# A change to a kernel

A Trainium2 kernel in raw Bass. Each change is traced through the code before it is run; then its result is given, and at the end why.

## The inputs

From the reference program:

~~~python
D_MODEL = 1024
BATCH = 1
SEQ = 1024
DEPTH = 1
DEC_BATCH = 8
DEC_SEQ = 1
PAST_LEN = 8192
PAGE_SIZE = 128
LRU_W = D_MODEL
LRU_HEADS = 16
LRU_BLOCK = LRU_W // LRU_HEADS
LRU_C = 8.0
CONV_W = 4
SSD_INNER = D_MODEL
SSD_HEADS = 16
SSD_HEAD_DIM = SSD_INNER // SSD_HEADS
SSD_GROUPS = 2
SSD_STATE = 128
SSD_CHUNK = 128
SSD_CONV_DIM = SSD_INNER + 2 * SSD_GROUPS * SSD_STATE
MIX_W = LRU_W + SSD_INNER
IN_COLS = 2 * LRU_W + SSD_INNER + SSD_CONV_DIM + SSD_HEADS
SPLITS = (LRU_W, 2 * LRU_W, 2 * LRU_W + SSD_INNER, 2 * LRU_W + SSD_INNER + SSD_CONV_DIM)
N_EXPERT_GROUPS = 4
EXPERTS_PER_GROUP = 8
N_EXPERTS = N_EXPERT_GROUPS * EXPERTS_PER_GROUP
TOP_K = 2
D_FF_EXPERT = D_MODEL // 2
MOE_BLOCK = 128
N_MOD = 6
LN_EPS = 1e-5
RMS_EPS = 1e-6
kernel_name = 'hymba_rglru_ssd_hmoe_step'
~~~

The reference program's inputs, by name, type and shape:

~~~text
x_prompt: float32 [1, 1024, 1024]
x_sample: float32 [8, 1, 1024]
c_prompt: float32 [1, 1024]
c_sample: float32 [8, 1024]
state_lru_conv: float32 [1, 8, 3, 1024]
state_lru_h: float32 [1, 8, 1024]
state_ssd_conv: float32 [1, 8, 3, 1536]
state_ssd: float32 [1, 8, 16, 64, 128]
w_ada: float32 [1, 1024, 6144]
b_ada: float32 [1, 6144]
w_in: float32 [1, 1024, 4624]
lru_conv_w: float32 [1, 4, 1024]
lru_conv_b: float32 [1, 1024]
lru_wa: float32 [1, 16, 64, 64]
lru_ba: float32 [1, 16, 64]
lru_wx: float32 [1, 16, 64, 64]
lru_bx: float32 [1, 16, 64]
lru_lambda: float32 [1, 1024]
lru_norm_g: float32 [1, 1024]
ssd_conv_w: float32 [1, 4, 1536]
ssd_conv_b: float32 [1, 1536]
ssd_dt_bias: float32 [1, 16]
ssd_a_log: float32 [1, 16]
ssd_d: float32 [1, 16]
ssd_norm_g: float32 [1, 1024]
w_out: float32 [1, 2048, 1024]
ln1_g: float32 [1, 1024]
ln1_b: float32 [1, 1024]
w_rg: float32 [1, 1024, 4]
b_rg: float32 [1, 4]
w_re: float32 [1, 1024, 32]
b_re: float32 [1, 32]
w_gate: float32 [1, 32, 1024, 512]
w_up: float32 [1, 32, 1024, 512]
w_down: float32 [1, 32, 512, 1024]
ln2_g: float32 [1, 1024]
ln2_b: float32 [1, 1024]
~~~

## The kernel

This version passes the check below. Parts that the changes do not touch are left out, as marked.

~~~python
from contextlib import ExitStack
import numpy as np
import concourse.bass as bass
from concourse import mybir
F32 = mybir.dt.float32
F32R = mybir.dt.float32r
I32 = mybir.dt.int32
U32 = mybir.dt.uint32
ALU = mybir.AluOpType
ACT = mybir.ActivationFunctionType
AX = mybir.AxisListType
P = 128
D = 1024
KT = D // P
SEQ = 1024
NT = SEQ // P
DEC = 8
CONV = 4
HEADS = 16
# ... lines 20 to 29 left out
CAP = 32
NOV = 64
# ... lines 32 to 37 stand in the diff
RMS_EPS = 1e-6
LRU_C = 8.0
class Chain:
    def __init__(self, eng, sem, base=0):
        self.eng, self.sem, self.base, self.n = eng, sem, base, 0
# ... lines 43 to 46 left out
def build_step(nc, x_prompt, x_sample, c_prompt, c_sample, state_lru_conv, state_lru_h, state_ssd_conv,
# ... lines 48 to 55 left out
    def dram(name, shape, dt=F32):
        return nc.dram_tensor(name, shape, dt, kind="Internal").ap()
    with ctx:
        NTT = NT + 1
        NBLK = NE + NOV + 8
        NO_TOKEN = 4096
        QW = P // CAP
# ... lines 63 to 69 stand in the diff
        xp1_d = dram("xp1_d", [SEQ + DEC, D])
        v_d = dram("v_d", [SEQ + DEC, D])
        f_d = dram("f_d", [2 * (SEQ + DEC), D])
# ... lines 73 to 76 left out
        yS = sb("yS", [P, 2 * KT, DEC])
# ... lines 78 to 87 left out
        PS = ctx.enter_context(nc.psum_tensor("PS", [P, 8, 512], F32))
        WORDS, SPLIT = 47640, 23936
        BIG = 2 * KT * TE + 4 * D
        upper_scope = ExitStack()
        upper = sb("upper", [P, WORDS - SPLIT], scope=upper_scope)
# ... lines 93 to 96 left out
        wo_scope.close()
        ring_scope = ExitStack()
# ... lines 99 to 105 stand in the diff
        wdts = sb("wdts", [P, 2, KT, HEADS], F32R, scope=first)
        sb("upper_end", [P, WORDS - SPLIT - BIG - 2 * KT * HEADS], scope=first)
        arena = sb("arena", [P, SPLIT], scope=first)
        exd = sb("exd", [P, KT, 2 * DEC], scope=first)
        Dch = sb("Dch", [P, KT], scope=first)
        def at(off, *dims, parts=P, base=None):
            n = int(np.prod(dims))
            a = base
            if base is None:
                a, off = (arena, off) if off < SPLIT else (upper, off - SPLIT)
            assert off + n <= a.shape[1], (off, dims)
            v = a[0:parts, off:off + n]
            if len(dims) == 2:
                v = v.rearrange("p (a b) -> p a b", a=dims[0])
            if len(dims) == 3:
                v = v.rearrange("p (a b c) -> p a b c", a=dims[0], b=dims[1])
            assert len(dims) < 4
            return v
# ... lines 124 to 129 left out
        dtr = sb("dtr", [P, 8, NT + 1, HEADS], scope=first)
        DT, DTA, ACS, TOT, CD, DXW = [dtr[:, i, :, :] for i in range(6)]
        wdt = sb("wdt", [P, KT, HEADS], scope=first)
        dtb = sb("dtb", [P, 2, HEADS], scope=first)
        Dh = sb("Dh", [HEADS, 1], scope=first)
# ... lines 135 to 141 stand in the diff
        pair = [[at(23936 + 8448 * s + 2112 * c, KT, 256) for s in range(2)] for c in range(4)]
        late = [at(8448 + 2048 * b, 2048) for b in range(2)]
        xt = [at(A0 + 1024 * t, D) for t in range(NT)]
        xt.append(at(22912, D, parts=DEC))
        cin, cs = [at(1024 * i, D, parts=9) for i in range(2)]
        prow = at(8448, D, parts=42)
# ... lines 148 to 151 left out
        xb2 = [at(A0 + 1060 * b, 1060) for b in range(2)]
        cacc = [at(16840 + TE * b, TE) for b in range(2)]
        cth = [at(18952 + TE * b, TE) for b in range(2)]
        xo = [at(21064 + TE * b, TE) for b in range(2)]
        xlc, gl, thr, thi, la, lt, yl = [at(TE * i, TE) for i in range(7)]
        la2 = yl
        xst = at(7 * TE, KT, P)
        SEG, ER = [at(A0 + 2048 * i, HEADS, P) for i in range(2)]
        zst, ysC, xw, xdt = [at(18816 + 1024 * i, KT, P) for i in range(4)]
        S = [at(12672 + 1024 * i, KT, P) for i in range(2)]
# ... lines 162 to 164 left out
        xbl = bada4[:, :, :].rearrange("p a n -> p (a n)")[:, 0:1060]
        wraw = [at(40832 + 2048 * b + 1024, KT, P) for b in range(2)]
        dcT = at(A0 + 520, 2 * DEC, parts=HEADS)
# ... lines 168 to 171 left out
        bcsb = at(0, 4, DEC * P)
        NS = 6
# ... lines 174 to 180 stand in the diff
        itmp = at(47400, NBLK).bitcast(I32)
        dtT = [at(o, 512, parts=HEADS) for o in (23176, 47128)]
        tokid = at(46208, NTT).bitcast(I32)
        in_first = []
        def sem(name):
            s = nc.alloc_semaphore(name)
            in_first.append(s)
            return s
# ... lines 189 to 224 left out
        uh_ready = sem("uh_ready")
        ul_ready = sem("ul_ready")
# ... lines 227 to 229 left out
        px_copied = [sem(f"px_copied{b}") for b in range(2)]
# ... lines 231 to 234 left out
        xo_stored = [sem(f"xo_stored{b}") for b in range(2)]
        cur_ready = [sem(f"cur_ready{b}") for b in range(2)]
        s0_loaded = [sem(f"s0_loaded{i}") for i in range(NS)]
        sn_stored = [sem(f"sn_stored{i}") for i in range(NS)]
        bcs_loaded = sem("bcs_loaded")
        xS_loaded = sem("xS_loaded")
        zS_loaded = sem("zS_loaded")
# ... lines 242 to 244 left out
        yr_ready = sem("yr_ready")
        ys_copied = sem("ys_copied")
        bcr_stored = sem("bcr_stored")
        acs_stored = sem("acs_stored")
# ... lines 249 to 254 left out
        xst_loaded = sem("xst_loaded")
        ysc_ready = sem("ysc_ready")
# ... lines 257 to 265 left out
        state_ready = sem("state_ready")
# ... lines 267 to 272 stand in the diff
        r_mm = sem("r_mm")
# ... lines 274 to 279 left out
        yl_ready = sem("yl_ready")
# ... lines 281 to 285 left out
        vector_once = sem("vector_once")
        (CS_READY, CT_READY, PT_READY, LAM_READY, DTE_IN, DTA_READY,
         DC_READY, BCR_READY, DCH_READY, EX_READY, ACS_COPIED, DXE_IN, ACST_READY) = \
            (1, 2, 4, 5, 6, 7, 8, 9, 10, 11, 13, 14, 15)
        scalar_once = sem("scalar_once")
# ... lines 291 to 298 stand in the diff
            @block.sync
            def _(sp):
# ... lines 301 to 310 left out
                def load_pair(c):
                    for s in range(2):
                        sp.dma_start(pair[c][s], wada_t[:, :, s * D + 256 * c:s * D + 256 * (c + 1)])\
# ... lines 314 to 325 left out
                sp.dma_start(dtb[:, 0, :], ssd_dt_bias[0:1, :].to_broadcast([P, HEADS])).then_inc(small_loaded, 16)
                sp.dma_start(dtb[:, 1, :], ssd_a_log[0:1, :].to_broadcast([P, HEADS])).then_inc(small_loaded, 16)
                sp.dma_start(wdt[:, :, :], win_t[:, :, COL_DT:COL_DT + HEADS]).then_inc(small_loaded, 16)
# ... lines 329 to 348 left out
                for j in range(NT):
# ... lines 350 to 353 left out
                    sp.wait_ge(acs_stored, 16)
# ... lines 355 to 370 stand in the diff
                        sp.wait_ge(i_mm, j)
# ... lines 372 to 394 left out
            def _(gp):
                step = Chain(gp, gc)
                step(gp.memset(ident[:, :], 0.0))
                gp.affine_select(out=ident[:, :], in_=ident[:, :], compare_op=ALU.not_equal, fill=1.0, base=0,
                                 pattern=[[-1, P]], channel_multiplier=1).then_inc(gpsimd_once, 1)
# ... lines 400 to 422 left out
                gp.affine_select(out=tri[:, :], in_=ones[:, :], compare_op=ALU.is_ge, fill=0.0, base=0,
                                 pattern=[[1, P]], channel_multiplier=-1).then_inc(gpsimd_once, 1)
# ... lines 425 to 427 left out
                gp.affine_select(out=EX, in_=EX, compare_op=ALU.is_ge, fill=0.0, base=HD - 1,
                                 pattern=[[-P, KT], [-1, P]], channel_multiplier=HD).then_inc(gpsimd_once, 1)
# ... lines 430 to 434 left out
                step(gp.affine_select(out=tokv[:, :], in_=tokv[:, :], compare_op=ALU.is_ge, fill=0.0,
                                      base=SEQ + DEC - 1, pattern=[[-P, NTT]], channel_multiplier=-1))
                step(gp.tensor_copy(tokS[:, 0, :], tokv[:, :]))
                step(gp.tensor_scalar(tokS[:, 1, :], tokv[:, :], float(QW * (SEQ + DEC)), None, ALU.add))
                step(gp.affine_select(out=tokS[:, 1, :], in_=tokS[:, 1, :], compare_op=ALU.is_ge, fill=0.0,
                                      base=SEQ + DEC - 1, pattern=[[-P, NTT]], channel_multiplier=-1))
# ... lines 441 to 448 stand in the diff
                with gp.Fori(0, 4) as i:
                    for b in range(2):
                        gp.wait_ge(xo_ready[b], i + 1)
                        gp.dma_start(x_d[bass.ds(i * 2 + b, 1), :, :].rearrange("a p t -> (a p) t"),
                                     xo[b]).then_inc(xo_stored[b], 16)
                        gp.wait_ge(xo_stored[b], i * 16 + 16)
                        gp.sem_inc(pool_gate, 1)
                s_in = state_ssd[0].rearrange("b (k h) p n -> k (h p) b n", h=2)
                s_out = sample_ssd[0].rearrange("b (k h) p n -> k (h p) b n", h=2)
# ... lines 458 to 464 stand in the diff
                    gp.dma_start(s0[k % NS], s_in[k]).then_inc(s0_loaded[k % NS], 16)
                def sn_out(k):
                    gp.wait_ge(yr_ready, k + 1)
                    gp.dma_start(s_out[k], s0[k % NS]).then_inc(sn_stored[k % NS], 16)
# ... lines 469 to 472 left out
                gp.dma_start(xS, x_d[:, :, SEQ:TE].rearrange("k p t -> p k t")).then_inc(xS_loaded, 16)
# ... lines 474 to 485 left out
                gp.tensor_tensor(xdS, xS[:, :, CONV - 1:4 * DEC:CONV], exd[:, :, 0:DEC], ALU.mult).then_inc(xdS_ready, 1)
                for k in range(3, NS):
# ... lines 488 to 495 left out
                z_out(4)
# ... lines 497 to 512 stand in the diff
                gp.memset(S[0], 0.0).then_inc(gpsimd_once, 1)
                gp.memset(BDa, 0.0).then_inc(gpsimd_once, 1)
                gp.memset(BDx, 0.0).then_inc(gpsimd_once, 1)
                step(gp.tensor_tensor(xdS, xS[:, :, CONV - 1:4 * DEC:CONV],
                                      Dch[:, :].unsqueeze(2).to_broadcast([P, KT, DEC]), ALU.mult))
# ... lines 518 to 524 stand in the diff
                        .then_inc(ysc_stored, 16)
                    gp.wait_ge(yl_ready, j + 1)
                    gp.dma_start(y_d[j], yl[:, 0:SEQ]).then_inc(yl_stored, 16)
                gp.wait_ge(ysc_stored, NT * 16)
# ... lines 529 to 534 stand in the diff
                for t in range(1, NT, 2):
                    act.dma_start(xt[t], x_prompt[0, t * P:(t + 1) * P, :]).then_inc(xt_loaded[t], 16)
                act.wait_ge(c_loaded, 32)
                act.activation(cs, cin, ACT.Tanh, scale=0.5).then_inc(scalar_once, 1)
                def xnT_out(t):
                    act.wait_ge(xnT_mm, t + 1)
                    act.activation(uT[:, :, t * P:(t + 1) * P],
                                   PS[:, 2 * (t % 2):2 * (t % 2) + 2, :].rearrange("p a (k t) -> p (a k) t", t=P),
                                   ACT.Copy).then_inc(xnT_ready, 1)
                act.wait_ge(c_zeroed, 2)
                for t in range(NT + 1):
                    rows = P if t < NT else DEC
                    act.wait_ge(var_ready, t + 1)
                    act.activation(lnst[0:rows, t % 2, 14:15], lnst[0:rows, t % 2, 13:14], ACT.Sqrt,
                                   bias=eps[0:rows, :]).then_inc(std_ready, 1)
# ... lines 550 to 553 left out
                act.activation(sm[:, 1, 0:8], sm[:, 0, 0:8], ACT.Exp, scale=-1.0).then_inc(scalar_once, 1)
                def conv_tile(b, r, t):
# ... lines 556 to 568 stand in the diff
                    act.activation(cso[:, bass.ds(t + KT, 1), 3:27].rearrange("p a (r k) -> p (a r) k", k=3),
                                   rows[:, :, 1:4], ACT.Copy).then_inc(al, 1)
# ... lines 571 to 573 left out
                    act.activation(cth[b], cacc[b], ACT.Tanh).then_inc(cth_ready[b], 1)
                def w_high(b, r, raw=None):
                    act.wait_ge(w_loaded[b], r * 16 + 16)
                    act.wait_ge(proj_mm[b], r)
                    act.activation(wss[b][:, 0, :, :], wsl[b] if raw is None else raw, ACT.Copy).then_inc(wh_ready[b], 1)
                w_high(0, 0)
                for k in range(KT):
# ... lines 581 to 584 left out
                    act.activation(us[:, 0, k, :], uT[:, k, :], ACT.Copy).then_inc(uh_ready, 1)
                act.wait_ge(small_loaded, 64)
                act.activation(wdts[:, 0, :, :], wdt[:, :, :], ACT.Copy).then_inc(uh_ready, 1)
# ... lines 588 to 594 stand in the diff
                        w_high(b, i + 1)
                        conv_tile(b, i, i * 2 + b)
                act.wait_ge(tensor_once, DTP_MM)
                act.wait_ge(mod_stored, 128)
                for a in range(2):
                    act.activation(dtT[a], PS[0:HEADS, 6 + a, :], ACT.Copy).then_inc(scalar_once, 1)
# ... lines 601 to 609 left out
                def s_decay(k):
                    act.wait_ge(vector_once, EX_READY)
                    act.wait_ge(s0_loaded[k % NS], 16 * (k // NS) + 16)
                    for n in range(DEC):
                        ins = act.activation(s0[k % NS][:, n, :], s0[k % NS][:, n, :], ACT.Copy,
# ... lines 615 to 639 left out
                for j in range(NT):
# ... lines 641 to 647 left out
                    act.activation(Btok, PS[:, 7, 0:2 * P].rearrange("p (g n) -> p g n", g=2), ACT.Copy)\
                        .then_inc(btok_ready, 1)
                    act.wait_ge(proj_mm[0], j + 11)
# ... lines 651 to 662 stand in the diff
                        .then_inc(al, 1)
                    act.wait_ge(seg_ready, j + 1)
                    act.activation(SEG, SEG, ACT.Exp).then_inc(segx_ready, 1)
                    if j + 1 < NT:
                        w_high(0, 11 + j, wraw[0])
# ... lines 668 to 678 stand in the diff
                                   bias=PT1[:, j, 5:6]).then_inc(thr_ready, 1)
                    act.wait_ge(thr_ready, j + 1)
                    act.activation(lt, thr, ACT.Tanh, scale=spl[:, j, 0:1], bias=spl[:, j, 0:1]).then_inc(lt_ready, 1)
                    act.activation(la, thr, ACT.Exp, scale=spl[:, j, 1:2], bias=spl[:, j, 1:2]).then_inc(la_ready, 1)
                    act.wait_ge(la_ready, j + 1)
                    if j > 0:
                        act.wait_ge(yl_stored, j * 16)
                        act.wait_ge(ys_copied, j)
                    act.activation(la2, la, ACT.Square).then_inc(la2_ready, 1)
                    act.wait_ge(i_mm, j + 1)
                    act.activation(thi.rearrange("p (a t) -> p a t", a=3), copy3(3), ACT.Tanh, scale=0.5,
# ... lines 690 to 695 left out
                act.activation(co.rearrange("p (a n) -> p a n", a=5), PS[0:27, 0:5, :], ACT.Copy).then_inc(scalar_once, 1)
                act.wait_ge(tensor_once, SO_MM)
                act.activation(So, PS[:, 6:8, :].rearrange("p a (k n) -> p (a k) n", n=P), ACT.Copy).then_inc(scalar_once, 1)
                act.wait_ge(tensor_once, HO_MM)
                act.activation(ho.rearrange("p (a n) -> p a n", a=2), PS[0:9, 0:2, :], ACT.Copy).then_inc(scalar_once, 1)
            @block.tensor
            def _(pe):
                pe.wait_ge(gpsimd_once, IDENT_MADE)
# ... lines 704 to 707 left out
                pe.wait_ge(vector_once, CT_READY)
# ... lines 709 to 720 left out
                def ada_pair(c):
# ... lines 722 to 724 left out
                    for k in range(KT):
                        for g in range(4):
                            mm = pe.matmul(PS[32 * g:32 * g + 32, 6 + c % 2, 0:P], cT[:, k, :],
                                           pair[c][g // 2][:, k, P * (g % 2):P * (g % 2) + P],
# ... lines 729 to 754 left out
                def project_split(b, w_round, by_slice=False, half_way=None):
                    pe.wait_ge(wh_ready[b], w_round + 1)
                    pe.wait_ge(wl_ready[b], w_round + 1)
                    for k in range(KT):
# ... lines 759 to 762 left out
                        if by_slice:
                            pe.wait_ge(uh_ready, k + 1)
# ... lines 765 to 771 stand in the diff
                for t in range(KT):
                    if t > 1:
                        pe.wait_ge(px_copied[t % 2], t // 2)
# ... lines 775 to 780 left out
                with pe.Fori(4, 6) as i:
                    for b in range(2):
                        pe.wait_ge(px_copied[b], i)
# ... lines 784 to 787 left out
                for s in range(2):
                    for k in range(KT):
                        for i, j in PARTS:
                            mm = pe.matmul(PS[0:HEADS, 6 + s, :], wdts[:, i, k, :], us[:, j, k, 512 * s:512 * s + 512],
# ... lines 792 to 796 left out
                pe.wait_ge(gpsimd_once, EX_MADE)
# ... lines 798 to 801 left out
                for t in range(NT):
# ... lines 803 to 809 stand in the diff
                project_split(1, 6)
                pe.wait_ge(scalar_once, CDS_READY)
                pe.transpose(PS[0:HEADS, 7, 392:392 + DEC], DT[0:DEC, NT, :], ident[0:DEC, 0:DEC])
                pe.transpose(PS[0:HEADS, 7, 392 + DEC:392 + 2 * DEC], CD[0:DEC, NT, :], ident[0:DEC, 0:DEC])\
                    .then_inc(tensor_once, 1)
                for i in range(4):
                    mm = pe.transpose(PS[0:DEC, 6, P * i:P * (i + 1)], BC[:, i, S0:TE:CONV], ident[:, :])
# ... lines 817 to 830 left out
                pe.wait_ge(gpsimd_once, TRI_MADE)
# ... lines 832 to 839 left out
                def chunk_products(j):
                    part = slice(j * P, (j + 1) * P)
                    if j > 0:
                        pe.wait_ge(ysc_ready, j)
# ... lines 844 to 850 left out
                for j in range(NT):
# ... lines 852 to 854 left out
                    pe.wait_ge(xst_loaded, j * 16 + 16)
                    pe.wait_ge(cbm_ready, j + 1)
                    pe.wait_ge(btok_ready, j + 1)
                    for k in range(KT):
                        mm = pe.transpose(PS[:, 6 + k // 4, P * (k % 4):P * (k % 4) + P], xst[:, k, :], ident[:, :])
# ... lines 860 to 872 left out
                    pe.wait_ge(xl_copied, j + 1)
                    for a in range(3):
                        mm = pe.matmul(PS[:, a, 0:CH], BDa, xlc[:, a * CH:(a + 1) * CH], start=True, stop=True)
# ... lines 876 to 878 left out
                    for h in range(HEADS):
# ... lines 880 to 889 left out
                    for a in range(3):
                        mm = pe.matmul(PS[:, 3 + a, 0:CH], BDx, xlc[:, a * CH:(a + 1) * CH], start=True, stop=True)
                    mm.then_inc(i_mm, 1)
                pe.wait_ge(ysc_ready, NT)
# ... lines 894 to 902 left out
                pe.wait_ge(yl_ready, NT)
# ... lines 904 to 907 left out
            def _(ve):
# ... lines 909 to 932 left out
                def x_stats(t, rows):
                    q, d = slice(0, rows), t % 2
# ... lines 935 to 939 left out
                def x_norm(t, rows):
                    q, d = slice(0, rows), t % 2
# ... lines 942 to 953 left out
                def w_low(b, r, raw=None):
                    ve.wait_ge(wh_ready[b], r + 1)
                    ve.tensor_tensor(wss[b][:, 1, :, :], wsl[b] if raw is None else raw, wss[b][:, 0, :, :],
# ... lines 957 to 967 left out
                step(ve.tensor_scalar(badaP[64:128, :, :], badaP[64:128, :, :], 1.0, None, ALU.add))
# ... lines 969 to 976 stand in the diff
                    ve.wait_ge(ss_mm, c + 1)
                    ve.tensor_copy(ssT[:, :, 2 * c:2 * c + 2, :],
# ... lines 979 to 985 stand in the diff
                        if k == 2 * c:
                            step(ve.tensor_tensor(rows, rows, ssT[:, 1, 2 * c:2 * c + 2, 1:9], ALU.mult))
                            ve.tensor_tensor(rows, rows, ssT[:, 0, 2 * c:2 * c + 2, 1:9], ALU.add).then_inc(sample_ready, 1)
                def u_low(k):
                    ve.wait_ge(uh_ready, k + 1)
                    ve.tensor_tensor(us[:, 1, k, :], uT[:, k, :], us[:, 0, k, :], ALU.subtract).then_inc(ul_ready, 1)
# ... lines 992 to 1006 left out
                def conv(out, row, cur, st, done):
                    st(ve.tensor_scalar(out, row[:, 0:TE], cur[:, 0:1], cur[:, 4:5], ALU.mult, ALU.add))
                    for k in (1, 2):
                        st(ve.scalar_tensor_tensor(out=out, in0=row[:, k:k + TE], scalar=cur[:, k:k + 1], in1=out,
                                                   op0=ALU.mult, op1=ALU.add))
                    ve.scalar_tensor_tensor(out=out, in0=row[:, 3:3 + TE], scalar=cur[:, 3:4], in1=out,
                                            op0=ALU.mult, op1=ALU.add).then_inc(done, 1)
                def conv_tile(b, r, t, out):
# ... lines 1015 to 1019 left out
                    conv(cacc[b], xb2[b], cur2[b], Chain(ve, vl, t * 3), conv_done[b])
                    ve.wait_ge(conv_done[b], r + 1)
                    ve.wait_ge(cth_ready[b], r + 1)
                    ve.scalar_tensor_tensor(out=out, in0=cth[b], scalar=1.0, in1=cacc[b], op0=ALU.add, op1=ALU.mult)\
                        .then_inc(xo_ready[b], 1)
                ve.wait_ge(uh_ready, KT + 1)
                ve.tensor_tensor(wdts[:, 1, :, :], wdt[:, :, :], wdts[:, 0, :, :], ALU.subtract).then_inc(ul_ready, 1)
# ... lines 1027 to 1034 stand in the diff
                    ve.tensor_tensor(modS[r], PS[:, 5 + r, :], bada4[:, r, :], ALU.add).then_inc(mod_ready, 1)
                for r in (1, 2):
                    with ve.Fori(2 * r - 2, 2 * r) as i:
                        for b in range(2):
                            w_low(b, i + 1)
                            ve.wait_ge(xo_stored[b], i * 16)
                            conv_tile(b, i, i * 2 + b, xo[b])
# ... lines 1042 to 1052 left out
                step(ve.tensor_tensor(raw[:, 0:NT, :], PS[:, 6, 128:256].rearrange("p (t h) -> p t h", h=HEADS),
                                      dtb[:, 0:1, :].to_broadcast([P, NT, HEADS]), ALU.add))
# ... lines 1055 to 1059 left out
                ve.scalar_tensor_tensor(out=DTA, in0=DT, scalar=-1.0, in1=dtb[:, 1:2, :].to_broadcast([P, NT + 1, HEADS]),
# ... lines 1061 to 1063 left out
                def s_step(k):
                    g, s = k // 4, s0[k % NS]
# ... lines 1066 to 1074 left out
                    ve.tensor_reduce(yr[:, k, :], t2t, AX.X, ALU.add).then_inc(yr_ready, 1)
                    ve.wait_ge(yr_ready, k + 1)
                ve.wait_ge(tensor_once, DC_MM)
                ve.tensor_copy(dcT, PS[0:HEADS, 7, 392:392 + 2 * DEC]).then_inc(vector_once, 1)
# ... lines 1079 to 1097 left out
                ve.tensor_copy(ACS[:, 0:NT, :], PS[:, 7, 0:P].rearrange("p (c h) -> p c h", h=HEADS))\
                    .then_inc(vector_once, 1)
                ve.tensor_copy(TOT[:, 0:NT, :], PS[:, 7, P:2 * P].rearrange("p (c h) -> p c h", h=HEADS))\
# ... lines 1101 to 1104 left out
                ve.tensor_copy(acsT, PS[:, 7, 2 * P:3 * P]).then_inc(vector_once, 1)
# ... lines 1106 to 1114 left out
                ve.wait_ge(gpsimd_once, XB_ZEROED)
# ... lines 1116 to 1124 left out
                for j in range(NT):
                    ve.wait_ge(er_ready, j + 1)
                    for h in range(HEADS):
                        ins = ve.tensor_scalar(SEG[:, h, :], SEG[:, h, :], ACS[:, j, h:h + 1], 0.0, ALU.subtract, ALU.min)
# ... lines 1129 to 1134 stand in the diff
                    ve.wait_ge(xt_mm, j + 1)
                    if j == 0:
                        ve.wait_ge(xo_stored[0], 16 * 8)
                        ve.wait_ge(xo_stored[1], 16 * 8)
                    xps = PS[:, 6:8, :].rearrange("p a (h q) -> p (a h) q", q=HD)
                    st(ve.tensor_tensor(heads(xdt), xps, per_head(DT, j).to_broadcast([P, HEADS, HD]), ALU.mult))
                    ve.tensor_tensor(heads(xw), xps, per_head(DXW, j).to_broadcast([P, HEADS, HD]), ALU.mult)\
# ... lines 1142 to 1157 left out
                    for h in range(HEADS):
# ... lines 1159 to 1169 left out
                    for k in range(KT):
                        if k == KT // 2:
                            ve.wait_ge(y_mm, j + 1)
                        ins = ve.scalar_tensor_tensor(out=ysC[:, k, :], in0=xst[:, k, :], scalar=Dch[:, k:k + 1],
# ... lines 1174 to 1176 left out
                    ve.scalar_tensor_tensor(out=ysC, in0=ysC, scalar=0.5, in1=zst, op0=ALU.mult, op1=ALU.mult)\
                        .then_inc(ysc_ready, 1)
# ... lines 1179 to 1185 left out
                    st(ve.memset(la[:, S0 - 1:TE:CONV], 0.0))
                    st(ve.tensor_copy(lt[:, S0 - 1:TE:CONV], PT1[:, j, 10:18]))
                    st(ve.tensor_tensor_scan(thr, la, lt, 0.0, ALU.mult, ALU.add))
                    if j + 1 < NT:
                        mask_products(j + 1)
# ... lines 1191 to 1199 stand in the diff
        nc.clear_and_free_semaphores(in_first)
        nc.all_engine_barrier()
# ... lines 1202 to 1229 left out
        WL = [split(big, D * i, D) for i in range(2 * KT)]
        wraw_o = [at(D * i, D, base=wo_raw) for i in range(2 * KT)]
        yraw = [at4(D * i, KT, P) for i in range(3)]
        yl3 = [split(big, 16384 + D * i, KT, P) for i in range(3)]
# ... lines 1234 to 1270 left out
        def sem(name):
            return ctx.enter_context(nc.semaphore("late_" + name))
# ... lines 1273 to 1314 left out
        yl_ready = sem("yl_ready")
# ... lines 1316 to 1350 left out
        vector_once = sem("vector_once")
# ... lines 1352 to 1356 left out
        gpsimd_once = sem("gpsimd_once")
# ... lines 1358 to 1371 left out
        with nc.Block() as block:
            @block.sync
            def _(sp):
# ... lines 1375 to 1432 left out
                for x in range(NE):
# ... lines 1434 to 1453 left out
                    if x == NE - 3:
# ... lines 1455 to 1460 left out
                        sp.dma_start(xf[NT][0:DEC, :], xp1_d[SEQ:SEQ + DEC, :]).then_inc(xf_loaded[NT], 16)
# ... lines 1462 to 1466 left out
                def load_f(t, rows):
                    for a in range(2):
                        row = a * (SEQ + DEC) + t * P
# ... lines 1470 to 1487 left out
            def _(gp):
# ... lines 1489 to 1499 left out
                gp.tensor_copy(lane[:, 0:1], lane_int[:, 0:1]).then_inc(gpsimd_once, 1)
# ... lines 1501 to 1521 left out
                gp.memset(xg[1], 0.0).then_inc(gpsimd_once, 1)
                gp.wait_ge(vector_once, A_READY)
                for a in range(2):
                    gp.affine_select(out=gtmp[a], in_=gtmp[a], compare_op=ALU.is_ge, fill=0.0, base=SEQ + DEC - 1,
                                     pattern=[[-P, NTT], [0, NE]], channel_multiplier=-1).then_inc(gpsimd_once, 1)
                gp.wait_ge(vector_once, APART_READY)
                gp.tensor_tensor(inblk, inblk, tokS[:, :, :].rearrange("p a t -> p (a t)").unsqueeze(2)
                                 .to_broadcast([P, 2 * NTT, NBLK]), ALU.mult).then_inc(gpsimd_once, 1)
                gp.wait_ge(gpsimd_once, XG_ZEROED)
# ... lines 1531 to 1561 left out
            def _(act):
                def wo_high(i):
                    act.wait_ge(wo_loaded[i // 4], 16)
                    col = 9 if i < KT else 8
                    act.activation(WH[i], wraw_o[i], ACT.Copy, scale=PT1[:, i % KT, col:col + 1]).then_inc(wh_ready, 1)
                def y_high(h):
# ... lines 1568 to 1570 left out
                    act.activation(yh[h % 2], yraw[h % 3], ACT.Copy).then_inc(yh_ready, 1)
# ... lines 1572 to 1582 left out
                def pa_out(q):
                    act.wait_ge(pa_mm, q + 1)
                    act.wait_ge(rs_ready, q + 1)
                    if q == QD:
                        act.activation(dpart, PS[:, 0, :], ACT.Copy, scale=rs[q % 2][:, 0:1]).then_inc(pa_read, 1)
# ... lines 1588 to 1597 left out
                def v_out(q):
# ... lines 1599 to 1601 left out
                    act.activation(vT[:, :, 0:r], PS[:, 6:8, :].rearrange("p a (k t) -> p (a k) t", t=P)[:, :, 0:r],
                                   ACT.Copy).then_inc(vT_ready, 1)
# ... lines 1604 to 1623 left out
                for q in range(1, NTT):
# ... lines 1625 to 1650 left out
                    if q == 1:
                        act.wait_ge(ysd_zeroed, 2)
                        act.activation(ySs[:, :, 0:DEC], yS[:, :, :], ACT.Copy).then_inc(ysdh_ready, 1)
                        act.activation(ysDq, yS[:, :, :], ACT.Square).then_inc(ysdq_ready, 1)
# ... lines 1655 to 1661 left out
                def hb_out(u):
                    act.wait_ge(gu_mm, u * QW + QW)
                    act.wait_ge(hT_mm, u)
                    act.activation(hb, PS[:, 3, 0:FH], ACT.Copy).then_inc(hb_ready, 1)
                def half_tanh(u):
                    act.wait_ge(hT_mm, u + 1)
                    act.wait_ge(h1_ready, u)
                    act.activation(hth, half[:, :, 0, :], ACT.Tanh, scale=0.5).then_inc(hth_ready, 1)
                def y_out(u, j, b):
                    act.wait_ge(down_mm, u + 1)
                    act.wait_ge(yo_stored[b], j * 16)
                    act.activation(yo[b], PS[:, 6, 0:DQ], ACT.Copy).then_inc(yo_ready, 1)
                def gate_copy(u, before):
                    new = act.value_load(ctl[0:1, bass.ds(u, 1)], min_val=0, max_val=1)
                    with act.If(new > 0):
# ... lines 1677 to 1679 left out
                        for q in range(QW):
                            act.wait_ge(gu_mm, before * QW + (q + 1))
                            act.activation(wcur[:, 1024 * q:1024 * q + 1024], ring[:, bass.ds(w + 1024 * q, 1024)],
                                           ACT.Copy).then_inc(gate_copied, 1)
# ... lines 1684 to 1713 left out
                for t in range(NTT):
                    rows = P if t < NT else DEC
# ... lines 1716 to 1722 left out
            def _(pe):
# ... lines 1724 to 1766 left out
                def out_tile(q):
                    t = ORDER[q]
                    for half in range(2):
                        h = 2 * t + half
                        pe.wait_ge(yh_ready, h + 1)
                        pe.wait_ge(yl_ready, h + 1)
# ... lines 1773 to 1812 left out
                pe.wait_ge(gpsimd_once, AM_READY)
# ... lines 1814 to 1825 left out
                pe.wait_ge(gpsimd_once, PLACES_READY)
# ... lines 1827 to 1901 left out
            def _(ve):
# ... lines 1903 to 1908 left out
                def y_low(h):
                    ve.wait_ge(yh_ready, h + 1)
                    ve.wait_ge(ysq_ready, h + 1)
                    ve.tensor_tensor(yl3[h % 3], yraw[h % 3], yh[h % 2], ALU.subtract).then_inc(yl_ready, 1)
# ... lines 1913 to 2054 left out
                ve.wait_ge(gpsimd_once, AM_READY)
# ... lines 2056 to 2095 left out
                ve.wait_ge(gpsimd_once, ROWIDX_MADE)
# ... lines 2097 to 2265 left out
~~~

## The check

Each version is built for the chip and then run in the instruction-level simulator with its race detector on. The run must end, and the outputs must be finite and agree with the reference within bounds. A version can fail by a data race, a semaphore race, a deadlock, NaN or inf, wrong values, a read of memory that it has not written, or a refusal by the build. The simulator fills memory that was never written with NaN and refuses most reads of bytes that still belong to an earlier tile. The race detector takes semaphore waits and drains, with what follows from them, as order. Queue order serves between TensorE's matmuls and transposes, except in the row-tile case below; on another engine it does not order a compute instruction's write after an earlier compute instruction's read, whatever the distance. It also counts as data races, when nothing orders them, two engines on one PSUM bank and 32-partition quadrant, reads included; two matmuls from different row tiles of one tiling mode into one bank and quadrant; and two Pool instructions in which different Q7 cores both read or both write the same 16 partitions, the cores being counted from each operand's start partition. A wait on an engine's compute instruction covers its earlier compute instructions. Most reads of SBUF or PSUM bytes last written under another tensor's name are refused, padding included.

## Change 1, to the kernel above

~~~diff
--- before.py
+++ after.py
@@ -32,6 +32,8 @@
 NMOD = 6
 TE = SEQ + DEC * CONV
 CH = TE // 3
+TU = SEQ + DEC
+CU = TU // 3
 S0 = SEQ + CONV - 1
 ALPHA = 2.0 ** 0.25
 LN_EPS = 1e-5
@@ -63,7 +65,7 @@
         DQ = D // QW
         mod_d = dram("mod_d", [1 + DEC, NMOD * D])
         x_d = dram("x_d", [KT, P, TE])
-        z_d = dram("z_d", [KT, P, TE])
+        z_d = dram("z_d", [KT, P, TU])
         y_d = dram("y_d", [2 * KT, P, SEQ])
         acs_d = dram("acs_d", [NT, HEADS * P])
         bcs_d = dram("bcs_d", [4, DEC * P])
@@ -99,7 +101,7 @@
         ring = sb("ring", [P, 11 * KT * FF], scope=ring_scope)
         ring_scope.close()
         big = sb("big", [P, BIG], F32R)
-        us = big[:, 0:2 * KT * TE].rearrange("p (s k t) -> p s k t", s=2, k=KT)
+        us = big[:, 0:2 * KT * TU].rearrange("p (s k t) -> p s k t", s=2, k=KT)
         wss = [big[:, 2 * KT * TE + 2048 * b:2 * KT * TE + 2048 * b + 2048].rearrange("p (s k c) -> p s k c", s=2, k=KT)
                for b in range(2)]
         first = ExitStack()
@@ -135,7 +137,7 @@
         bada4 = sb("bada4", [P, 3, 512], scope=first)
         lnst = sb("lnst", [P, 2, 16], scope=first)
         sm = sb("sm", [P, 8, 24], scope=first)
-        uT = at(0, KT, TE)
+        uT = at(0, KT, TU)
         BC = at(8448, 4, TE)
         wsl = [at(12672 + 1024 * b, KT, P) for b in range(2)]
         A0 = 14720
@@ -174,7 +176,7 @@
         s0 = [at(o, DEC, P) for o in (4096, 5120, 6144, A0 + 1024, A0 + 2048, A0 + 3072)]
         t2t = at(7168, DEC, P)
         xS = at(23176, KT, 4 * DEC)
-        zS = at(23432, KT, 4 * DEC)
+        zS = at(23432, KT, DEC)
         xdS, yr = at(23688, KT, DEC), at(23752, KT, DEC)
         acsT = at(47000, P)
         EX = at(45184, KT, P, parts=HEADS)
@@ -267,6 +269,8 @@
         y_mm = sem("y_mm")
         yhalf_mm = sem("yhalf_mm")
         xl_copied = sem("xl_copied")
+        xl_spread = sem("xl_spread")
+        px_spread = [sem(f"px_spread{b}") for b in range(2)]
         lhist_set = sem("lhist_set")
         xlc_ready = sem("xlc_ready")
         gl_ready = sem("gl_ready")
@@ -291,8 +295,8 @@
         (CSIG_READY, LAMEXP, DTT_READY, DT_EXP, CDS_READY, DXE_READY, CO_READY, SO_READY, HO_READY) = \
             (1, 2, 4, 6, 7, 9, 10, 11, 12)
         gpsimd_once = sem("gpsimd_once")
-        (IDENT_MADE, TRI_MADE, EX_MADE, _, UZ, XB2_ZEROED, XB_ZEROED, BD_ZEROED) = \
-            (1, 2, 3, 6, 7, 9, 11, 13)
+        (IDENT_MADE, TRI_MADE, EX_MADE, XB2_ZEROED, XB_ZEROED, BD_ZEROED) = \
+            (1, 2, 3, 8, 10, 12)
         win_t = w_in[0].rearrange("(k p) n -> p k n", p=P)
         wada_t = w_ada[0].rearrange("(k p) n -> p k n", p=P)
         with nc.Block() as block:
@@ -355,16 +359,19 @@
                     if j > 0:
                         sp.wait_ge(y_mm, j)
                     else:
-                        sp.wait_ge(yr_ready, KT)
-                        for i in range(NS):
-                            sp.wait_ge(sn_stored[i], 16 * ((KT + NS - 1 - i) // NS))
+                        for i in (3, 4, 5):
+                            sp.wait_ge(sn_stored[i], 16)
                     sp.dma_start(SEG, acs_d[j:j + 1, :].to_broadcast([P, HEADS * P])
                                  .rearrange("p (h l) -> p h l", h=HEADS)).then_inc(r_loaded, 16)
+                    if j > 0:
+                        sp.wait_ge(ysc_ready, j)
+                    else:
+                        sp.wait_ge(yr_ready, KT)
+                        for b in range(2):
+                            sp.wait_ge(xo_stored[b], 16 * 4)
+                    sp.dma_start(xst, x_d[:, :, j * P:(j + 1) * P].rearrange("k p t -> p k t")).then_inc(xst_loaded, 16)
                     for b in range(2):
                         sp.wait_ge(xo_stored[b], 16 * 8)
-                    if j > 0:
-                        sp.wait_ge(ysc_ready, j)
-                    sp.dma_start(xst, x_d[:, :, j * P:(j + 1) * P].rearrange("k p t -> p k t")).then_inc(xst_loaded, 16)
                     sp.dma_start(zst, z_d[:, :, j * P:(j + 1) * P].rearrange("k p t -> p k t")).then_inc(zst_loaded, 16)
                     sp.wait_ge(gpsimd_once, BD_ZEROED)
                     if j > 0:
@@ -441,8 +448,6 @@
                 gp.tensor_scalar(desc[:, :], itmp[:, 0:EG], -1.0, float(EG), ALU.mult, ALU.add).then_inc(gpsimd_once, 1)
                 gp.tensor_copy(eidx[:, :], itmp[:, 0:NE]).then_inc(gpsimd_once, 1)
                 gp.tensor_copy(qidx[:, :], itmp[:, :]).then_inc(gpsimd_once, 1)
-                gp.wait_ge(vector_once, CT_READY)
-                gp.memset(uT[:, :, SEQ:TE], 0.0).then_inc(gpsimd_once, 1)
                 gp.wait_ge(xnT_mm, NT)
                 for b in range(2):
                     gp.memset(xb2[b][:, 0:3], 0.0).then_inc(gpsimd_once, 1)
@@ -458,7 +463,7 @@
                 def z_out(n):
                     b, i = n % 2, n // 2
                     gp.wait_ge(xo_ready[b], i + 7)
-                    gp.dma_start(z_d[n], xo[b]).then_inc(xo_stored[b], 16)
+                    gp.dma_start(z_d[n], xo[b][:, 0:TU]).then_inc(xo_stored[b], 16)
                 def s0_in(k):
                     if k >= NS:
                         gp.wait_ge(sn_stored[k % NS], 16 * (k // NS))
@@ -497,16 +502,16 @@
                 sn_out(3)
                 sn_out(4)
                 z_out(5)
+                gp.wait_ge(vector_once, ACST_READY)
+                gp.dma_start(acs_d.rearrange("c (h l) -> (c h) l", h=HEADS), acsT).then_inc(acs_stored, 16)
                 sn_out(5)
                 sn_out(6)
                 z_out(6)
                 sn_out(7)
                 z_out(7)
-                gp.wait_ge(vector_once, ACST_READY)
-                gp.dma_start(acs_d.rearrange("c (h l) -> (c h) l", h=HEADS), acsT).then_inc(acs_stored, 16)
                 for b in range(2):
                     gp.wait_ge(xo_stored[b], 16 * 8)
-                gp.dma_start(zS, z_d[:, :, SEQ:TE].rearrange("k p t -> p k t")).then_inc(zS_loaded, 16)
+                gp.dma_start(zS, z_d[:, :, SEQ:TU].rearrange("k p t -> p k t")).then_inc(zS_loaded, 16)
                 gp.wait_ge(mod_stored, 128)
                 gp.memset(xbl[:, 0:3], 0.0).then_inc(gpsimd_once, 1)
                 gp.wait_ge(wl_ready[0], 10)
@@ -518,7 +523,7 @@
                 step(gp.tensor_tensor(yr, yr, xdS, ALU.add))
                 step(gp.tensor_scalar(yr, yr, 0.5, None, ALU.mult))
                 gp.wait_ge(zS_loaded, 16)
-                step(gp.tensor_tensor(yS[:, KT:2 * KT, :], yr, zS[:, :, CONV - 1:4 * DEC:CONV], ALU.mult))
+                step(gp.tensor_tensor(yS[:, KT:2 * KT, :], yr, zS, ALU.mult))
                 for j in range(NT):
                     gp.wait_ge(ysc_ready, j + 1)
                     gp.dma_start(y_d[KT:2 * KT, :, j * P:(j + 1) * P].rearrange("k p t -> p k t"), ysC)\
@@ -529,6 +534,10 @@
                 gp.wait_ge(yl_stored, NT * 16)
             def copy3(b):
                 return PS[:, b:b + 3, 0:CH]
+            def tokens3(b):
+                return PS[:, b:b + 3, 0:CU]
+            def sample8(b):
+                return PS[:, b + 2, CU - DEC:CU]
             @block.scalar
             def _(act):
                 step = Chain(act, ac)
@@ -556,13 +565,15 @@
                     act.wait_ge(proj_mm[b], r + 1)
                     act.wait_ge(gpsimd_once, XB2_ZEROED)
                     act.wait_ge(conv_done[b], r)
-                    act.activation(xb2[b][:, 3:3 + TE].rearrange("p (a t) -> p a t", a=3), copy3(3 * b),
-                                   ACT.Copy).then_inc(px_copied[b], 1)
-                    act.wait_ge(px_copied[b], r + 1)
+                    act.activation(xb2[b][:, 3:3 + TU].rearrange("p (a t) -> p a t", a=3), tokens3(3 * b),
+                                   ACT.Copy).then_inc(px_spread[b], 1)
+                    act.wait_ge(px_spread[b], r + 1)
                     rows = xb2[b][:, SEQ + 3:SEQ + 3 + 4 * DEC].rearrange("p (r k) -> p r k", k=4)
+                    act.activation(rows[:, :, 3], sample8(3 * b), ACT.Copy).then_inc(px_copied[b], 1)
                     act.wait_ge(cur_ready[b], r + 1)
                     act.activation(rows[:, :, 0:3], cur2[b][:, 5:29].rearrange("p (r k) -> p r k", k=3),
                                    ACT.Copy).then_inc(hist_set[b], 1)
+                    act.wait_ge(px_copied[b], r + 1)
                     act.wait_ge(hist_set[b], r + 1)
                     act.activation(cso[:, bass.ds(t + KT, 1), 0:3].rearrange("p a k -> p (a k)"),
                                    xb2[b][:, SEQ:SEQ + 3], ACT.Copy).then_inc(al, 1)
@@ -588,7 +599,7 @@
                 def z_tile(b, i):
                     act.wait_ge(proj_mm[b], i + 7)
                     act.wait_ge(xo_ready[b], i + 6)
-                    act.activation(cth[b].rearrange("p (a t) -> p a t", a=3), copy3(3 * b), ACT.Tanh,
+                    act.activation(cth[b][:, 0:TU].rearrange("p (a t) -> p a t", a=3), tokens3(3 * b), ACT.Tanh,
                                    scale=0.5).then_inc(cth_ready[b], 1)
                 with act.Fori(0, 6) as i:
                     for b in range(2):
@@ -651,12 +662,14 @@
                     if j > 0:
                         act.wait_ge(xlc_ready, j)
                     act.wait_ge(gpsimd_once, XB_ZEROED)
-                    act.activation(xbl[:, 3:3 + TE].rearrange("p (a t) -> p a t", a=3), copy3(0),
-                                   ACT.Copy).then_inc(xl_copied, 1)
-                    act.wait_ge(xl_copied, j + 1)
+                    act.activation(xbl[:, 3:3 + TU].rearrange("p (a t) -> p a t", a=3), tokens3(0),
+                                   ACT.Copy).then_inc(xl_spread, 1)
+                    act.wait_ge(xl_spread, j + 1)
                     rows = xbl[:, SEQ + 3:SEQ + 3 + 4 * DEC].rearrange("p (r k) -> p r k", k=4)
+                    act.activation(rows[:, :, 3], sample8(0), ACT.Copy).then_inc(xl_copied, 1)
                     act.activation(rows[:, :, 0:3], PT1[:, j, 18:42].rearrange("p (r k) -> p r k", k=3),
                                    ACT.Copy).then_inc(lhist_set, 1)
+                    act.wait_ge(xl_copied, j + 1)
                     act.wait_ge(lhist_set, j + 1)
                     act.activation(cso[:, j, 0:3], xbl[:, SEQ:SEQ + 3], ACT.Copy).then_inc(al, 1)
                     act.activation(cso[:, j, 3:27].rearrange("p (r k) -> p r k", k=3), rows[:, :, 1:4], ACT.Copy)\
@@ -668,11 +681,12 @@
                     act.wait_ge(proj_mm[1], j + 11)
                     if j > 0:
                         act.wait_ge(yl_ready, j)
+                        act.wait_ge(ys_copied, j)
                     if j == 0:
                         act.wait_ge(yr_ready, KT)
                         for i in range(NS):
                             act.wait_ge(sn_stored[i], 16 * ((KT + NS - 1 - i) // NS))
-                    act.activation(gl.rearrange("p (a t) -> p a t", a=3), copy3(3), ACT.Gelu_apprx_tanh)\
+                    act.activation(gl[:, 0:TU].rearrange("p (a t) -> p a t", a=3), tokens3(3), ACT.Gelu_apprx_tanh)\
                         .then_inc(gl_ready, 1)
                     act.wait_ge(r_mm, j + 1)
                     act.activation(thr.rearrange("p (a t) -> p a t", a=3), copy3(0), ACT.Tanh, scale=0.5,
@@ -765,7 +779,7 @@
                             pe.wait_ge(ul_ready, k + 1)
                         for i, j in PARTS:
                             for a in range(3):
-                                mm = pe.matmul(PS[:, 3 * b + a, 0:CH], wss[b][:, i, k, :], us[:, j, k, a * CH:(a + 1) * CH],
+                                mm = pe.matmul(PS[:, 3 * b + a, 0:CU], wss[b][:, i, k, :], us[:, j, k, a * CU:(a + 1) * CU],
                                                start=(k == 0 and (i, j) == PARTS[0]),
                                                stop=(k == KT - 1 and (i, j) == PARTS[-1]))
                     mm.then_inc(proj_mm[b], 1)
@@ -803,7 +817,7 @@
                     pe.transpose(PS[:, 6, 128 + HEADS * t:128 + HEADS * (t + 1)], dtT[t // 4][:, P * (t % 4):P * (t % 4) + P],
                                  ident[0:HEADS, 0:HEADS])
                 for k in range(KT):
-                    mm = pe.matmul(PS[0:DEC, 6, 128 + HEADS * NT:128 + HEADS * NTT], uT[:, k, S0:TE:CONV], wdt[:, k, :],
+                    mm = pe.matmul(PS[0:DEC, 6, 128 + HEADS * NT:128 + HEADS * NTT], uT[:, k, SEQ:TU], wdt[:, k, :],
                                    start=(k == 0), stop=(k == KT - 1))
                 mm.then_inc(tensor_once, 1)
                 pe.wait_ge(xo_ready[1], 6)
@@ -969,8 +983,7 @@
                 step(ve.tensor_scalar(bada4[0:64, 2, :], bada4[0:64, 2, :], 1.0, None, ALU.add))
                 ve.wait_ge(xnT_ready, NT)
                 ve.wait_ge(xnT_mm, NT + 1)
-                ve.wait_ge(gpsimd_once, UZ)
-                step(ve.tensor_copy(uT[:, :, S0:TE:CONV], PS[:, 0, 0:64].rearrange("p (k t) -> p k t", k=KT)))
+                step(ve.tensor_copy(uT[:, :, SEQ:TU], PS[:, 0, 0:64].rearrange("p (k t) -> p k t", k=KT)))
                 def u_pair(c):
                     ve.wait_ge(ada_mm, c + 1)
                     ve.tensor_tensor(modP[:, c, :], PS[:, 6 + c % 2, 0:P], badaP[:, c, :], ALU.add).then_inc(mod0_ready, 1)
@@ -979,7 +992,7 @@
                                    PS[:, 4 + c % 2, 0:P].rearrange("p (s i n) -> p s i n", s=2, i=2)[:, :, :, 0:9])\
                         .then_inc(ss_ready, 1)
                     ve.wait_ge(ss_ready, c + 1)
-                    rows = uT[:, 2 * c:2 * c + 2, S0:TE:CONV]
+                    rows = uT[:, 2 * c:2 * c + 2, SEQ:TU]
                     for k in (2 * c, 2 * c + 1):
                         ve.tensor_scalar(uT[:, k, 0:SEQ], uT[:, k, 0:SEQ], ssT[:, 1, k, 0:1], ssT[:, 0, k, 0:1],
                                          ALU.mult, ALU.add).then_inc(u_ready, 1)
@@ -1027,8 +1040,9 @@
                 def z_tile(b, i):
                     ve.wait_ge(cth_ready[b], i + 7)
                     ve.wait_ge(xo_stored[b], i * 16 + 64)
-                    ve.scalar_tensor_tensor(out=xo[b].rearrange("p (a t) -> p a t", a=3),
-                                            in0=cth[b].rearrange("p (a t) -> p a t", a=3), scalar=1.0, in1=copy3(3 * b),
+                    ve.scalar_tensor_tensor(out=xo[b][:, 0:TU].rearrange("p (a t) -> p a t", a=3),
+                                            in0=cth[b][:, 0:TU].rearrange("p (a t) -> p a t", a=3), scalar=1.0,
+                                            in1=tokens3(3 * b),
                                             op0=ALU.add, op1=ALU.mult).then_inc(xo_ready[b], 1)
                 def mod_out(r):
                     ve.wait_ge(late_mm, KT * r)
@@ -1129,6 +1143,7 @@
                     ins.then_inc(seg_ready, 1)
                     if j == 0:
                         mask_products(0)
+                    ve.wait_ge(xl_copied, j + 1)
                     ve.wait_ge(lhist_set, j + 1)
                     ve.wait_ge(al, j * 2 + 26)
                     conv(xlc, xbl, PT1[:, j, :], st, xlc_ready)
@@ -1191,9 +1206,8 @@
                     st(ve.tensor_copy(hso[:, j, 0:1], thr[:, SEQ - 1:SEQ]))
                     st(ve.tensor_copy(hso[:, j, 1:9], thr[:, S0:TE:CONV]))
                     ve.wait_ge(gl_ready, j + 1)
-                    ve.tensor_tensor(yl, thr, gl, ALU.mult).then_inc(yl_ready, 1)
-                    ve.wait_ge(yl_ready, j + 1)
-                    ve.tensor_copy(yS[:, j, :], yl[:, S0:TE:CONV]).then_inc(ys_copied, 1)
+                    ve.tensor_tensor(yl[:, 0:SEQ], thr[:, 0:SEQ], gl[:, 0:SEQ], ALU.mult).then_inc(yl_ready, 1)
+                    ve.tensor_tensor(yS[:, j, :], thr[:, S0:TE:CONV], gl[:, SEQ:TU], ALU.mult).then_inc(ys_copied, 1)
                     if j + 1 < NT:
                         w_low(1, 11 + j, wraw[1])
                 ve.wait_ge(ys_copied, NT)
~~~

### Trace

1. Hunks in order.
- Constants: TU=1032, CU=344 (TE=1056, CH=352 stay).
- `z_d` becomes [KT,P,TU]; `us` and `uT` have rows of TU; `zS` shrinks to KT×8.
- New semaphores `xl_spread`, `px_spread[b]`; the `UZ` count is dropped and later `gpsimd_once` values fall by one.
- SP: waits before SEG, xst and zst change.
- Pool: the uT memset and its CT_READY wait go; the acs_d store moves ahead of `sn_out(5)`; z stores are narrower.
- ScalarE: tile copies become a compact copy plus `sample8`; z and gelu narrow; one `ys_copied` wait is added.
- TensorE: projections use CU; the dt product reads `uT[:, k, SEQ:TU]`.
- VectorE: uT sample slices, z, xl_copied wait, yl and yS.

2. Shapes. 3·344=1032. Token 1024 sits in bank b+2 at 1024−688=336=CU−DEC, so `sample8` names exactly the eight samples. `uT` ends at 8256, below BC at 8448. `us` needs 16512 words of the 16896 before `wss`. Each matmul writes 344 fp32 in one bank, under 512.

3. Is every uT word written without the memset? `xnT_out` writes columns 0..1023 and `tensor_copy(uT[:, :, SEQ:TU], PS[:, 0, 0:64]...)` writes 1024..1031 of each k. All 1032 are covered, so no consumer of `uT[:, k, :]` meets an unwritten word.

4. What did the removed waits protect? `cin`/`cs` lie at 0..2047, under uT. The vector copy is preceded by `xnT_ready` NT and `xnT_mm` NT+1, the latter from TensorE, which also waits CT_READY. The exact place of the x transposes relative to `pe.wait_ge(vector_once, CT_READY)` is in left-out lines. The prompt-token writes of uT by ScalarE touch the same cs bytes and were never behind UZ. Pool's next writes, the xb2 zeros, remain behind `xnT_mm` NT, so xt is already consumed.

5. `gpsimd_once` counts: IDENT 1, TRI 2, EX 3, desc/eidx/qidx 4–6, xb2 zeros 7 and 8, xbl 9, S[0] 10, BDa 11, BDx 12. XB2_ZEROED=8, XB_ZEROED=10, BD_ZEROED=12 agree.

6. Conv row. The compact copy fills columns 3..1034. `rows` spans 1027..1058, stride 4. The copy's last eight columns, 1027..1034, overlap rows 0 and 1, so both later writes need it complete: `act.wait_ge(px_spread[b], r + 1)` stands before both. `rows[:,:,3]` writes 1030,…,1058; `rows[:,:,0:3]` the rest. Conv reads up to 3+1056−1=1058, all written. Trip r=0 waits 1, r=5 waits 6, one increment per call.

7. Can VectorE read before `rows[:,:,3]` lands? Its waits in `conv_tile` are left out. `hist_set` is incremented by a later ScalarE instruction, and covers the earlier one. For xbl the wait on `xl_copied` is printed. Before cso reads, ScalarE waits on both. TensorE reuses banks behind px_copied/xl_copied, whose instruction is now the last PSUM read.

8. xbl reuse at j+1: `xlc_ready` j+1 is behind VectorE's `al` wait (j*2+26), which covers the cso reads of trip j. The write after read is ordered through VectorE.

9. z tiles: ScalarE writes `cth[b][:,0:TU]`, VectorE reads the same range, xo 0:TU is stored to z_d[n] of [P,TU]. zS reads SEQ:TU, [P,8,8], behind `xo_stored` 128 on both. The product `yr*zS` has matching shape. The x tiles still store full TE rows, so xS keeps its stride.

10. Moved acs store: can Pool's ACST_READY wait block VectorE for ever? Before it Pool has issued z_out(4) and z_out(5). `z_tile(0,3)` and `z_tile(1,3)` need xo_stored 112, i.e. four x and three z stores each: z 0,2,4 and 1,3,5. Those are already issued. No `s0_in` occurs after `z_out(4)` in the printed tail, so s_step 6 and 7 need nothing later either. VectorE's `XB_ZEROED` wait follows the acsT copy. No cycle appears; VectorE lines 1079–1097 are left out.

11. SEG at j=0: words 14720..16767. s0[3] occupies 15744..16767; s0[4] and s0[5] occupy 16768..18815, which is ER. `sn_stored` 16 for 3, 4, 5 covers all three, each stored once. The rest of SEG held, among others, xb2[0] and dcT (15240..15255). dcT's product is finished at EX_READY=11, and acs_stored follows ACST_READY=15. xb2 readers precede the s0[3] cycle through yr_ready.

12. xst at j=0: words 7392..8415. t2t ends at 8191 and is freed by `yr_ready` KT. s0[2] ends at 7167, so slots 0–2 do not overlap. uT's k=7 row reaches 8255, past t2t, and TensorE reads its sample part in the dt product; VectorE consumes that product (`raw`, DT) before the decays that lead to yr_ready. The x_d source is complete at xo_stored 64: Pool waits after every x store, so no z store can supply those counts.

13. What lost order through r_loaded or xst_loaded? zst overlaps cacc/cth and still waits xo_stored 128. xw/xdt overlap cth/xo, and VectorE waits xo_stored 128 itself at j=0. la, lt and yl overlap s0[0..2]; ScalarE's gelu block still waits all sn_stored before writing any of them. xlc (0..1055) overlaps only bcsb, whose reads VectorE has waited for through yr_ready. Waits of `chunk_products` and ER's producer are partly left out.

14. yl split: VectorE writes yl 0:1024, then yS from `thr[:, S0:TE:CONV]` (1027..1055, eight) and `gl[:, SEQ:TU]` (eight). The second read comes after yl_ready, so could ScalarE overwrite gl or thr at j+1? `act.wait_ge(ys_copied, j)` is placed before the gl write, and thr's write follows on the same engine. For j=1 it needs 1, for j=7 it needs 7, each already produced by the preceding VectorE trip. The store reads `yl[:, 0:SEQ]` only. la2's overwrite waits yl_stored.

15. Forecast. The riskiest new access is SEG's earlier load into bytes shared with s0[3] and dcT; the sn_stored and acs_stored waits close it. The next is gl/thr reuse after the split, closed by the added ys_copied wait. No fault shows in the printed lines; the remaining doubt lies in left-out waits that may have leaned on the later acs store. The version is expected to pass.

Verdict before the run: it passes the check (chance of passing: 83 in 100).

### Result

The version failed with a data race.

~~~text
RaceCondition: Single-core race (core 0)
WRITE(big) without proper synchronization with prior op WRITE(upper) that updates pair_loaded3 to 16, but this WRITE only waited on pair_loaded3 >= 0. The prior op is SDMA packets on HWDGE queue of SP (qSPDynamicHW) engines 0,1,2,3,4,5,6,7,8,9,10,11,12,13,14,15 (#14 on engine 0).
Prior Instruction I-66 :  SP DMACopy out=[dt.float32@upper_set+6336:[[23704, 128], [256, 8], [1, 256]]] in=[dt.float32@in_w_ada_dram_set+768:[[6144, 128], [786432, 8], [1, 256]]] queue=qSPDynamicHW mode=Copy oob_is_err=True cce_op=AluOpType.bypass single_packet=False ant_dge_precooked=True  update:S[pair_loaded3]+=16
Current Instruction I-4865 : DVE TensorTensor wait:S[uh_ready]>=1 out=[dt.float32r@big_set+8256:[[20992, 128], [1, 1032]]] in=[dt.float32@arena_set:[[23936, 128], [1, 1032]], dt.float32r@big_set:[[20992, 128], [1, 1032]]] op=AluOpType.subtract  update:S[ul_ready]++1
~~~

## Trying a fix

The message sets VectorE's write of `big` 8256..9287, which is `us[:, 1, 0, :]` in `u_low(0)`, against SP's load of `pair[3][0]` into `upper` 6336..8383; evidently both tensors start at the same address. `pair` is laid out in steps of 2112 = 2·TE and 8448 = KT·TE, so at the old pitch `us[:, s, 2c:2c+2, :]` covered only `pair[c][s]`. The changed `us` line makes the second half start at KT·TU = 8256, so its k=0 row enters 128 words of pair 3, while `uh_ready` 1 vouches only for early pairs. The other rows reach at most into pairs no later than k//2. The repair can put the second half back at 8448; keeping the TE pitch and slicing TU columns restores the whole row-to-pair match without a wait that delays `u_low(0)`.

~~~diff
--- before.py
+++ after.py
@@ -102,5 +102,5 @@
         ring_scope.close()
         big = sb("big", [P, BIG], F32R)
-        us = big[:, 0:2 * KT * TU].rearrange("p (s k t) -> p s k t", s=2, k=KT)
+        us = big[:, 0:2 * KT * TE].rearrange("p (s k t) -> p s k t", s=2, k=KT)[:, :, :, 0:TU]
         wss = [big[:, 2 * KT * TE + 2048 * b:2 * KT * TE + 2048 * b + 2048].rearrange("p (s k c) -> p s k c", s=2, k=KT)
                for b in range(2)]
~~~

Row k of half s starts again at 8448·s + 1056·k, so `u_low(0)` writes 8448..9479, inside `pair[0][1]`'s stretch and clear of pair 3. Shapes stay TU wide, so the copies from `uT` and the CU-wide matmuls still match, and the 24 spare words per row are never read. `wss` is unmoved. The remaining risk is a later fault hidden so far, in the earlier SEG and xst loads or the split conv row, whose waits partly stand in left-out lines. Chance of passing: 82 in 100.

The patched version passed the check.

The run confirms that the old pitch removes the race. The patch cures it: rows and pairs match again, no wait is added, and only the packing of `us` is given up. It was not run on a chip. "never read" holds only through `us`: words 1032..1055 also lie in `pair[0][0]`, which TensorE reads. That `uh_ready` 1 does not cover pair 3 is what the message reports with "only waited on pair_loaded3 >= 0"; which early pairs it does cover was inferred, since its producer's waits are partly left out.

## Why change 1 failed

The rule is the check's: between engines, only semaphore waits and drains, with what follows from them, order accesses. The Trainium skill's overview says that engines synchronize only through semaphores, so a chip may multiply with overwritten weights, or let the load land on the low part of u. Before the change, the TE pitch kept each row of `us` on its own pair's bytes, so a row needed no order behind a later pair.

The trace in hindsight. Step 2 stopped short: "`us` needs 16512 words of the 16896 before `wss`" is true but not enough. It took a smaller buffer as safe and checked only its upper neighbour. Shrinking the rows also moved every row of `us` but the first downward, the s=1 rows by 192 to 360 words, and no step compared that with the other tenant of those bytes.

The printed line `pair = [[at(23936 + 8448 * s + 2112 * c, KT, 256)...` showed it: offsets from 23936, the value of `SPLIT`, fall in `upper`, with the old strides written as literals. `u_low` prints only a `uh_ready` wait, so order behind the last pair needed proof.

Step 15's "No fault shows in the printed lines" was therefore false. Its choice of SEG's earlier load as the riskiest new access was wrong too: the access that failed was the repacked `us`, which step 15 does not name. Step 13's "xlc (0..1055) overlaps only bcsb" is also false as written, since `uT` and `cin` lie on those words too. The patched version changes only the `us` line, so its pass shows no fault in the SEG, xst and gl/thr accesses, as far as the check reaches.

To carry over. When a change alters the row length of a packed view, recompute each row's span and compare it with every buffer that shares those bytes, whether or not its offsets are literals of the old length. Where a row meets bytes that it did not meet before, find the wait that orders the two accesses. A shrinking view can move onto bytes that are still being loaded or read.
